# A change to a kernel

A Trainium2 kernel in raw Bass. Each change is traced through the code before it is run; then its result is given, and at the end why.

## The inputs

From the reference program:

~~~python
D_MODEL = 1024
BATCH = 1
SEQ = 256
DEPTH = 2
HEAD_DIM = 64
HGRN_WIDTH = D_MODEL // 4
HGRN_HEADS = HGRN_WIDTH // HEAD_DIM
HGRN_KEY_DIM = HEAD_DIM
HGRN_VAL_DIM = HEAD_DIM
HGRN_KEY_WIDTH = HGRN_HEADS * HGRN_KEY_DIM
HGRN_CHUNK = 64
ATTN_WIDTH = 3 * D_MODEL // 8
ATTN_HEADS = ATTN_WIDTH // HEAD_DIM
DILATED_PAIRS = ((128, 1), (512, 4), (2048, 16))
ATTN_BLOCK = 128
NUM_BUCKETS = 32
MAX_DISTANCE = 2048
SSM_WIDTH = D_MODEL - HGRN_WIDTH - ATTN_WIDTH
SSM_HEADS = SSM_WIDTH // HEAD_DIM
SSM_GROUPS = 2
SSM_STATE = 128
SSM_CONV = 4
SSM_CHUNK = 64
SSM_CONV_CH = SSM_WIDTH + 2 * SSM_GROUPS * SSM_STATE
MIX_WIDTH = HGRN_WIDTH + ATTN_WIDTH + SSM_WIDTH
IN_SIZES = (HGRN_KEY_WIDTH, HGRN_KEY_WIDTH, HGRN_WIDTH, HGRN_WIDTH, ATTN_WIDTH, ATTN_WIDTH, ATTN_WIDTH, SSM_WIDTH, SSM_CONV_CH, SSM_HEADS)
IN_COLS = 2 * HGRN_KEY_WIDTH + 2 * HGRN_WIDTH + 3 * ATTN_WIDTH + SSM_WIDTH + SSM_CONV_CH + SSM_HEADS
PEER_HEADS = 8
PEER_NKEYS = 128
PEER_DKEY = 128
def setup_inputs(seed=0):
    out = dict(first_inputs(seed))
    for name, value in second_inputs(seed + 1).items():
        if name != "x":
            out[name + "_2"] = value
    return out
def setup_inputs(seed=0):
    import zlib
    import numpy as np
    out = dict(_drawn_inputs(seed))
    spreads = {}
    factors = {'hgrn_norm_w': 5.056,
     'q_norm_w': 8.0,
     'k_norm_w': 8.0,
     'rel_bias': 2.783,
     'ssm_d': 4.402,
     'ffn_norm_w': 8.0,
     'ret_gn_2': 8.0,
     'sg_ln_2': 8.0,
     'norm_xa_2': 8.0,
     'norm_mem_2': 8.0,
     'norm_ffn_2': 3.745,
     'final_norm_2': 2.852}
    for name, (base, spread) in spreads.items():
        noise = np.random.default_rng([zlib.crc32(name.encode()), seed]).standard_normal(out[name].shape)
        drawn = base * np.exp(spread * noise) if base else spread * noise
        out[name] = jnp.asarray(drawn.astype(out[name].dtype))
    for name, factor in factors.items():
        out[name] = (out[name] * factor).astype(out[name].dtype)
    return out
~~~

## The kernel

This version passes the check below. Parts that the changes do not touch are left out, as marked.

~~~python
from collections import defaultdict
from contextlib import ExitStack, contextmanager
import numpy as np
import concourse.bass as bass
from concourse import mybir
ALU = mybir.AluOpType
ACT = mybir.ActivationFunctionType
AX = mybir.AxisListType
F32 = mybir.dt.float32
F32R = mybir.dt.float32r
U32 = mybir.dt.uint32
BF16 = mybir.dt.bfloat16
I32 = mybir.dt.int32
P = 128
T = 256
D = 1024
TT = T // P
KD = D // P
DEPTH = 2
# ... lines 20 to 23 left out
HG_HEADS, AT_HEADS, SS_HEADS = 4, 6, 6
# ... lines 25 to 30 left out
REL = T + P - 1
NKEYS, TOPK, PEER_HEADS = 128, 16, 8
HC = PEER_HEADS * 2
CHUNK = 64
SPANS = [32, 16, 8, 4, 2, 1]
# ... lines 36 to 43 left out
STAGES = 4
# ... lines 45 to 72 left out
HYBRID_BLOCKS = [
# ... lines 74 to 78 left out
MIX_ORDER = [(8, 0), (8, 1), (9, 0), (9, 1), (8, 2), (8, 3), (9, 2), (9, 3)]
FRONT = [(j, n) for j, block in enumerate(HYBRID_BLOCKS[:8]) for n in range(2 if block[4] == 256 else 4)] + MIX_ORDER
# ... lines 81 to 86 left out
def second_chunks():
    def keys(l, pair):
        return [((l, "k", pair, n), "xa_k_2", l, 4 * n, 4, 256 * pair, 256) for n in range(2)]
# ... lines 90 to 104 left out
        for half in range(2):
# ... lines 106 to 109 left out
        for half, n in ((0, 0), (0, 1), (1, 0), (1, 1), (0, 2), (0, 3), (1, 2), (1, 3)):
# ... lines 111 to 115 left out
        for half in range(2):
# ... lines 117 to 126 left out
        for half in range(2):
# ... lines 128 to 141 left out
HYBRID_PARAMS = {}
# ... lines 143 to 145 left out
N_HYBRID = sum(n for _, n in HYBRID_PARAMS.values())
# ... lines 147 to 153 left out
N_COMMON = 3 * P + 16
# ... lines 155 to 158 left out
    def __init__(self, before=None):
# ... lines 160 to 164 left out
        self.path, self.counts, self.layer = [], defaultdict(int), None
    def count(self, name=None, stream=None):
        counted = stream or self.own_name
        self.counts[counted] += 1
        if name:
            name = self.named(name)
            assert name not in self.steps.marks, name
            self.steps.marks[name] = (counted, [(loop, base[counted]) for loop, _, base in self.path],
                                      self.counts[counted])
        return self.steps.semaphores[counted], 16 if stream else 1
# ... lines 175 to 183 left out
        self.layer = None
# ... lines 185 to 200 left out
        semaphore = self.steps.semaphores[counted]
        if known is None:
            return semaphore, 1
        mine = {name: i for name, i, _ in self.path}
# ... lines 205 to 221 left out
    def at(self, name, back=0):
        if self.steps.known is None:
            return self.steps.semaphores["dma_start"], 1
        marks = self.steps.known.marks
        if self.named(name) in marks:
            return self.value(*marks[self.named(name)], back)
        last = [f"{name}@hybrid{DEPTH - 1}"]
        return self.value(*marks[next(k for k in (name, *last) if k in marks)], back)
    def mine(self, lag=0):
        loops = [(loop, base[self.own_name]) for loop, _, base in self.path]
        return self.value(self.own_name, loops, self.counts[self.own_name] - lag)
def constants():
    p = np.arange(P)[:, None]
    common = np.zeros((P, N_COMMON), np.float32)
# ... lines 236 to 256 left out
    for n, span in enumerate(MASKED):
        at = 2 * (T + P) + REL + n * P
# ... lines 259 to 262 left out
        at = h * (T + P)
# ... lines 264 to 266 left out
    at = 4 * (T + P)
# ... lines 268 to 272 left out
    return {"common": common, "hybrid_const": hybrid, "second_const": second}
def build(nc, dram, out, steps):
    ctx = ExitStack()
    with ctx:
# ... lines 277 to 283 stand in the diff
            pass
        HT_LO = sb("h_t_lo", [P, KD, T], F32R)
        with nc.sbuf_tensor("ring_lo", [P, RAW_SLOTS, CHUNK_SIZE], F32R) as RAW_LO:
# ... lines 287 to 289 left out
        COMMON = sb("common_sb", [P, N_COMMON])
        with nc.sbuf_tensor("hot_second0", [P, GROUP, 2, P], F32R) as HOT2_EVEN:
            pass
        with nc.sbuf_tensor("h_t_expert", [P, KD, T], F32R) as HT_EXPERT:
            pass
        PHASE = sb("phase_sb", [P, max(N_PHASE_CONST, KD * T)])
        HPAR = sb("hybrid_params", [P, N_HYBRID])
        LB = sb("lower", [P, 16])
        STAT = sb("stat", [P, 128])
        with nc.sbuf_tensor("one_hot", [P, 3072], F32) as ONE:
            pass
        with nc.sbuf_tensor("hot_first", [P, 2, GROUP, P], F32R) as HOT1, \
                nc.sbuf_tensor("hot_mask", [P, GROUP, P], BF16) as MASK:
            pass
        with nc.sbuf_tensor("out_hi", [P, OUT_SLOTS, D], F32R) as OUT_HI:
# ... lines 305 to 310 left out
        KEYS = sb("keys", [P, P])
        with nc.sbuf_tensor("out_lo", [P, OUT_SLOTS, D], F32R) as OUT_LO:
            pass
        HOT2_ODD = sb("hot_second1", [P, GROUP, 2, P], F32R)
        with nc.sbuf_tensor("hk_first", [P, T], F32) as HK_FIRST, nc.sbuf_tensor("hk_second", [P, T, 2], BF16) as HK_SECOND, \
                nc.sbuf_tensor("gate_parts", [P, T, 2], F32R) as PARTS:
# ... lines 317 to 319 left out
        with nc.sbuf_tensor("arena", [P, 32768 + STAGES * GROUP * 64], F32) as ARENA:
# ... lines 321 to 333 left out
        with nc.sbuf_tensor("held_lo", [P, HELD, 512], F32R) as HELD_LO:
            pass
        DOWN_HI, DOWN_LO = sb("down_hi", [P, 2, 2 * D], F32R), sb("down_lo", [P, 2, 2 * D], F32R)
        UP_HI, UP_LO = sb("up_hi", [P, 2, 2 * D], F32R), sb("up_lo", [P, 2, 2 * D], F32R)
        with nc.sbuf_tensor("held_hi", [P, HELD_SLOTS, 512], F32R) as HELD_HI:
            pass
        HT_HI = sb("h_t_hi", [P, KD, T], F32R)
        NUMBERS = sb("numbers", [P, P], BF16)
        PS = ctx.enter_context(nc.psum_tensor("ps", [P, 8, 512], F32))
# ... lines 343 to 388 left out
        (PQ, SC, SC2, CAND, EQ, TOPV, TOPI, TOPF, BESTI, KI, KF_, BESTV, OFF), end = carve(
            after_scr, PEER_HEADS * T, TT * HC * P, HC * P, *[PEER_HEADS * 256] * 2, *[HC * TOPK] * 3, P,
            2 * P, 2 * P, TT * P, TT * P)
        assert end <= GATES
        PQ = split(PQ, "p (h t) -> p h t", h=PEER_HEADS)
        SC = split(SC, "p (t c n) -> p t c n", t=TT, c=HC)
# ... lines 395 to 400 left out
        packed, at = [], 0
# ... lines 402 to 424 left out
        QKVG, ZG, GT, QKR, R, VN, YC = (split(a, "p (t n) -> p t n", t=TT) for a in (QKVG, ZG, GT, QKR, R, VN, YC))
# ... lines 426 to 461 left out
        def split_block(sp, l, j, n):
            before = next((i for i in range(j - 2, -1, -2) if (i, n) in FRONT), None)
            if before is not None:
                sp.e.wait_ge(*sp.at(f"h{before}c{n}_mm"))
            name, _, _, c0, w = HYBRID_BLOCKS[j]
            k, cols, slot = front_shape(j)[0], COLUMNS[name], 4 * (j % 2) + n
            ap = bass.AP(tensor=dram[name].tensor, offset=l * (D * cols) + k * n * P * cols + c0,
                         ap=[[cols, P], [P * cols, k], [1, w]])
            sp.e.dma_start(front_raw(j, n, RAW), ap).then_inc(*sp.count(f"h{j}c{n}_in", f"dma_w{slot}"))
        def front_high(a, *chunks):
            for j, n in chunks:
                g = FRONT.index((j, n))
                a.e.wait_ge(*a.at(f"h{j}c{n}_in"))
                if g >= FRONT_SLOTS:
                    a.e.wait_ge(*a.at("h{}c{}_mm".format(*FRONT[g - FRONT_SLOTS])))
                a.e.activation(front_hi(j, n), front_raw(j, n, RAW), ACT.Copy).then_inc(*a.count(f"h{j}c{n}_hi"))
        def front_low(v, *chunks):
            for j, n in chunks:
                v.e.wait_ge(*v.at(f"h{j}c{n}_hi"))
                v.e.tensor_tensor(front_raw(j, n, RAW_LO), front_raw(j, n, RAW), front_hi(j, n).bitcast(F32), ALU.subtract) \
                    .then_inc(*v.count(f"h{j}c{n}_lo"))
        def front_chunk(pe, j, n, tag, x, free=()):
            k, w = front_shape(j)
            pe.e.wait_ge(*pe.at(f"l1{k * n // 4}{tag}" if tag[0] == "@" else f"{tag}_l1{k * n // 4}"))
            pe.e.wait_ge(*pe.at(f"h{j}c{n}_lo"))
            for name in free:
                pe.e.wait_ge(*pe.at(name))
            hi, lo = front_hi(j, n), front_raw(j, n, RAW_LO)
            last = KD // k - 1
            if j in (0, 4, 5, 10, 11):
                for c in range(-(-w // P)):
                    cw = min(P, w - c * P)
                    for kc in range(k):
                        for i, (y, z) in enumerate(((hi, x[0]), (hi, x[1]), (lo, x[0]))):
                            m = pe.e.matmul(PS[0:cw, 2 * (j % 2) + c // 2, (c % 2) * T:(c % 2 + 1) * T],
                                            y[:, kc, c * P:c * P + cw], z[:, k * n + kc, :],
                                            start=n == 0 and c % 2 == 0 and kc == 0 and i == 0,
                                            stop=n == last and kc == k - 1 and i == 2, skip_group_check=True)
            else:
                for t in range(TT):
                    o = slice(t * P, (t + 1) * P)
                    for kc in range(k):
                        for i, (z, y) in enumerate(((x[0], hi), (x[0], lo), (x[1], hi))):
                            m = pe.e.matmul(PS[:, 2 * (j % 2) + t, 0:w], z[:, k * n + kc, o], y[:, kc, :],
                                            start=n == 0 and kc == 0 and i == 0, stop=n == last and kc == k - 1 and i == 2)
            m.then_inc(*pe.count(f"h{j}c{n}_mm"))
            if n == last:
                pe.mark(f"h{j}_mm")
# ... lines 510 to 518 left out
        def lead_high(a, b):
            a.e.wait_ge(*a.at(f"down_in{b}"))
            for j in range(2):
                a.e.wait_ge(*a.at(lead_slot_free(b, j)))
                a.e.activation(lead_slot(b, j), lead_raw(b, j, RAW), ACT.Copy).then_inc(*a.count(f"lead_hi{b}{j}"))
# ... lines 524 to 539 left out
        def peer_block(sp, which, b, slot, l, name=None):
# ... lines 541 to 561 left out
        def raw(which, slot):
# ... lines 563 to 575 left out
            return RING[:, b % 2, (2 + j) * D:(3 + j) * D]
        def enter_add(v, s, t, half):
            v.e.wait_ge(*v.at(f"out_last{t}{half}@hybrid{s - 1}"))
# ... lines 579 to 585 stand in the diff
            m.then_inc(*pe.count(f"t{t}{half}@in{s}"))
        def enter_scaled(v, s, weight, t, half):
            v.e.wait_ge(*v.at(f"t{t}{half}@in{s}"))
            w = weight[:, 4 * half:4 * half + 4].unsqueeze(2).broadcast_to([P, 4, P])
# ... lines 590 to 592 left out
        def enter_high(a, s, half):
            for t in range(TT):
                o = (slice(None), slice(4 * half, 4 * half + 4), slice(t * P, (t + 1) * P))
                a.e.wait_ge(*a.at(f"m{t}{half}@in{s}"))
                a.e.activation(HT_HI[o], HT[o], ACT.Copy).then_inc(*a.count(f"h{t}{half}@in{s}"))
        def enter_low(v, s, t, half):
            o = (slice(None), slice(4 * half, 4 * half + 4), slice(t * P, (t + 1) * P))
            v.e.wait_ge(*v.at(f"h{t}{half}@in{s}"))
            v.e.tensor_tensor(HT_LO[o], HT[o], HT_HI[o].bitcast(F32), ALU.subtract).then_inc(*v.count(f"l{t}{half}@in{s}"))
# ... lines 602 to 608 stand in the diff
            norm_rstd(v, f"in{s}")
            for t in range(TT):
                v.e.tensor_scalar(diagonal[:, t * P:(t + 1) * P], IDENT, STAT[:, 54 + t:55 + t], None, ALU.mult) \
                    .then_inc(*v.count(f"diagonal@in{s}" if t else None))
        def root_rows(pe, s, diagonal):
            pe.e.wait_ge(*pe.at(f"diagonal@in{s}"))
            pe.e.matmul(PS[:, 4, 0:T], ONES.broadcast_to([P, P]), diagonal, start=True, stop=True) \
                .then_inc(*pe.count(f"rows@in{s}"))
        def root_table(a):
            a.e.wait_ge(*a.mine())
            a.e.activation(STAT[:, 63:64], COMMON[:, 0:1], ACT.Sqrt).then_inc(*a.count())
        def spin(pe, n, bank):
            for _ in range(n):
                pe.e.matmul(PS[:, bank, 0:T], IDENT, COMMON[:, 0:T], start=True, stop=True)
# ... lines 623 to 647 left out
        def product_piece(pe, blocks, j, kind, n):
            _, _, k, _, w = blocks[j]
            W, bank = ring(j, k, w), 2 * (j % 2)
            for kc in range(k):
# ... lines 652 to 655 left out
                else:
                    cw = min(P, w - n * P)
                    m = pe.e.matmul(PS[0:cw, bank + n // 2, (n % 2) * T:(n % 2 + 1) * T], W[:, kc, n * P:n * P + cw],
# ... lines 659 to 667 stand in the diff
            for l in p.layers("hybrid", DEPTH):
                p.e.wait_ge(*p.at("hybrid_start"))
                p.e.wait_ge(*p.mine())
                p.e.tensor_tensor(LB[:, 15:16], COMMON[:, 0:1], COMMON[:, 0:1], ALU.add).then_inc(*p.count())
                if l == 0:
                    p.e.wait_ge(*p.at("bias_out"))
                    p.e.dma_start(HANK, bass.AP(tensor=bias_rows.tensor, offset=0,
                                                ap=[[1, P], [REL, AT_HEADS], [1, T]])) \
                        .then_inc(*p.count("hank_in", "dma_bias_in"))
                else:
                    p.e.wait_ge(*p.at("bias_kept@hybrid0"))
# ... lines 679 to 682 left out
                p.e.memset(RESET.rearrange("p (n s) -> p n s", s=CHUNK)[:, :, 1:], 1.0).then_inc(*p.count())
                p.e.memset(RESET.rearrange("p (n s) -> p n s", s=CHUNK)[:, :, 0:1], 0.0).then_inc(*p.count("reset"))
# ... lines 685 to 691 stand in the diff
                    lead_lows(p, sort)
                if l + 1 < DEPTH:
                    hybrid_params(p, l + 1)
                else:
                    p.e.dma_start(KEYS[:, 0:KD], bass.AP(tensor=dram["second_par"].tensor, offset=SECOND_PARAMS["norm_mix"][0],
                                                         ap=[[N_SECOND, P], [1, KD]])) \
                        .then_inc(*p.count(f"params@in{DEPTH}", "dma_params"))
        def hybrid_scalar(a, l):
            if l:
# ... lines 701 to 716 stand in the diff
            else:
                a.e.wait_ge(*a.at(f"x11@in{l}"))
            front_high(a, (0, 3), (1, 0), (1, 1), (2, 0), (2, 1))
# ... lines 720 to 725 left out
            for t in range(TT):
                a.e.activation(HV[:, t, :], PS[:, 2 + t, 0:HG_W], ACT.Copy, scale=STAT[:, 54 + t:55 + t]) \
                    .then_inc(*a.count("h1_ev" if t else None))
            a.e.wait_ge(*a.at("sum"))
            a.e.activation(RISE, SUM, ACT.Exp).then_inc(*a.count())
            a.e.wait_ge(*a.at("fall64"))
            a.e.activation(W64, W64, ACT.Exp, scale=-1.0).then_inc(*a.count("decay64"))
            def decay(span):
                w = DECAYED[span].rearrange("p (n i s) -> p n i s", i=2, s=span)
                a.e.wait_ge(*a.at(f"fall{span}"))
                for i in range(2):
                    a.e.activation(w[:, :, i, :], w[:, :, i, :], ACT.Exp, scale=2.0 * i - 1.0) \
                        .then_inc(*a.count(f"decay{span}" if i else None))
# ... lines 739 to 773 left out
            for s in (0, 64):
                a.e.activation(grams[s:s + 32, :, :, s + 32:s + 64],
                               PS[s:s + 32, 6:8, :].rearrange("p i (n t) -> p i n t", t=P)[:, :, :, s + 32:s + 64],
                               ACT.Copy).then_inc(*a.count("merge32" if s else None))
# ... lines 778 to 792 left out
            a.e.activation(HEADS, PS[:, 4, :], ACT.Copy).then_inc(*a.count())
# ... lines 794 to 820 left out
            a.e.activation(DT[0:SS_HEADS, 3, :], DT[0:SS_HEADS, 2, :], ACT.Exp).then_inc(*a.count())
            a.e.activation(STAT[0:SS_HEADS, 56:57], hpar("a_log")[0:SS_HEADS], ACT.Exp).then_inc(*a.count())
            a.e.wait_ge(*a.mine())
            a.e.activation(DT[0:SS_HEADS, 3, :], DT[0:SS_HEADS, 3, :], ACT.Ln, bias=1.0).then_inc(*a.count("dt_log"))
            for n in range(5):
                a.e.wait_ge(*a.at(f"pt{n}"))
                w = min(4, 18 - 4 * n) * P
                a.e.activation(PT.rearrange("p h k t -> p (h k t)")[:, n * 512:n * 512 + w], PS[:, PROB_BANKS[n], 0:w],
                               ACT.Copy).then_inc(*a.count(f"pt{n}_ev"))
# ... lines 830 to 835 left out
            for g in (1, 0):
                a.e.wait_ge(*a.at(f"dec{g}"))
                a.e.activation(DEC[:, 3 * g:3 * g + 3, :], DEC[:, 3 * g:3 * g + 3, :], ACT.Exp).then_inc(*a.count(f"dec_exp{g}"))
# ... lines 839 to 842 left out
            root_table(a)
            norm_high(a, "mx", PIECES[:2])
            front_high(a, (9, 0), (9, 1))
            a.e.wait_ge(*a.at("ss_ms"))
            a.e.activation(STAT[:, 24:28], STAT[:, 16:20], ACT.Sqrt).then_inc(*a.count("ss_sd"))
            front_high(a, (8, 2), (8, 3))
            norm_high(a, "mx", PIECES[2:])
            front_high(a, (9, 2), (9, 3))
            front_high(a, (10, 0))
            query_squares(8)
            norm_high(a, "n2", PIECES[:2])
# ... lines 854 to 870 stand in the diff
                a.e.wait_ge(*a.at(f"act_mm{b}"))
                a.e.activation(act_of(b), PS[:, act_bank(b), :], ACT.Gelu_apprx_tanh).then_inc(*a.count(f"act_ev{b}"))
            lead_high(a, LEAD_SPLIT[1])
            for b in range(LEAD):
# ... lines 875 to 877 left out
                if b == LEAD - 3:
                    a.e.wait_ge(*a.at("best_off"))
                    a.e.activation(BESTV, OFF, ACT.Exp).then_inc(*a.count("best_exp"))
# ... lines 881 to 889 left out
            def gates_high(s):
                if s // 2 >= STAGES and s % 2 == 0:
                    a.e.wait_ge(*a.at(f"late_out{s // 2 - STAGES}"))
                a.e.wait_ge(*a.at(f"sum{s}"))
                a.e.activation(gates_of(s), gate_sums(s, 0), ACT.Copy).then_inc(*a.count(f"high{s}"))
# ... lines 895 to 911 left out
            def high(which, slot, name):
                to = DOWN_HI if which == "down" else UP_HI
                a.e.activation(to[:, slot, :], raw(which, slot), ACT.Copy).then_inc(*a.count(name))
            def up_high(b, j):
# ... lines 916 to 920 left out
                a.e.activation(OUT_HI[:, out_slot(b, j), :], up_raw(b, j), ACT.Copy).then_inc(*a.count(f"up_hi{b}{j}"))
            for b in range(HELD):
                if b < STAGES:
                    a.e.wait_ge(*a.at(f"late_out{GROUPS_OF_TOKENS - STAGES + b}"))
                if b + 1 in SPLIT:
# ... lines 926 to 929 left out
                    a.e.activation(held_slot(b + 1), act_of(b + 1), ACT.Copy).then_inc(*a.count(f"held_hi{b + 1}"))
                    up_high(b + 1, 1)
                if b == HELD - 10:
                    a.e.activation(HT_EXPERT[:, :, :], HT[:, :, :], ACT.Copy).then_inc(*a.count("ht_hi"))
# ... lines 934 to 943 left out
            def coef_high(b, name):
                a.e.activation(COEF_HI[:, b, :], GELU[:, b, :], ACT.Copy).then_inc(*a.count(name))
# ... lines 946 to 982 left out
            coef_high(1, "coef_hi_last1")
        def hybrid_tensor(pe, l):
# ... lines 985 to 995 stand in the diff
                if (j, n) == (0, 3):
                    root_rows(pe, l, DIAGONAL)
                front_chunk(pe, j, n, f"@in{l}", (HT_HI, HT_LO), ["bias_sb@in0"] if l == 0 and j == 1 else ())
            pe.e.wait_ge(*pe.at(f"root@in{l}"))
            if l == 0:
                pe.e.wait_ge(*pe.at("hank_in"))
                for h in range(AT_HEADS):
# ... lines 1003 to 1005 left out
            def piece(j, n):
                free = [f"h{j - 2}_ev"] + (["pt4_ev"] if j == 7 else [])
                front_chunk(pe, j, n, f"@in{l}", (HT_HI, HT_LO), free if n == 0 else ())
# ... lines 1009 to 1018 left out
            def level(span, bank, free):
                pe.e.wait_ge(*pe.at(f"w{span}"))
# ... lines 1021 to 1159 left out
            for j, n in MIX_ORDER[:7]:
                if (j, n) == (9, 0):
                    mix_turn(pe, 1, "mix")
                front_chunk(pe, j, n, "mx", (HT_HI, HT_LO))
            query_turn(0)
            front_chunk(pe, *MIX_ORDER[7], "mx", (HT_HI, HT_LO))
            for j, n in QUERY_ORDER:
                if (j, n) == (10, 1):
                    query_turn(1)
                if (j, n) == (10, 2):
                    pe.e.wait_ge(*pe.at("n2_diagonal"))
                    pe.e.matmul(PS[:, 4, 0:T], ONES.broadcast_to([P, P]), DIAGONAL, start=True, stop=True) \
                        .then_inc(*pe.count("n2_rows"))
# ... lines 1173 to 1187 stand in the diff
                        at = 2 * D + j * D + half * 512
                        m = pe.e.matmul(PS[:, 2 * t + half, :], coefficients[:, t * P:(t + 1) * P],
# ... lines 1190 to 1323 left out
            enter_turn(pe, l + 1, 0, 0)
            out_before(1, 1)
# ... lines 1326 to 1331 stand in the diff
            v.e.tensor_tensor(LB[:, 0:2], LB[:, 6:8], LB[:, 8:10], ALU.add).then_inc(*v.count())
            v.e.wait_ge(*v.mine())
            v.e.reciprocal(LB[:, 0:2], LB[:, 0:2]).then_inc(*v.count())
            v.e.wait_ge(*v.mine())
            v.e.tensor_tensor(off, off, LB[:, 0:2].unsqueeze(1).broadcast_to([P, DEPTH, 2]), ALU.mult) \
                .then_inc(*v.count())
            v.e.wait_ge(*v.mine())
            v.e.tensor_tensor(LB[:, 10:12], LB[:, 6:8], LB[:, 6:8], ALU.subtract).then_inc(*v.count())
            v.e.tensor_tensor(LB[:, 12:14], LB[:, 6:8], LB[:, 8:10], ALU.add).then_inc(*v.count())
            v.e.wait_ge(*v.mine())
            v.e.tensor_tensor(LB[:, 12:14], LB[:, 12:14], LB[:, 6:8], ALU.subtract).then_inc(*v.count())
            v.e.wait_ge(*v.at("bias_mm@in0"))
        def hybrid_vector(v, l):
            def bc(ap, n):
                return ap.unsqueeze(2).broadcast_to([P, ap.shape[1], n])
# ... lines 1347 to 1354 left out
            if l:
                front_low(v, (0, 0))
# ... lines 1357 to 1363 stand in the diff
            enter_low(v, l, 1, 0)
            if l:
                enter_add(v, l, 0, 1)
# ... lines 1367 to 1373 stand in the diff
                front_low(v, (0, 2))
            enter_low(v, l, 0, 1)
            enter_low(v, l, 1, 1)
            enter_root(v, l, DIAGONAL)
            front_low(v, (0, 3), (1, 0))
            v.e.wait_ge(*v.at(f"rows@in{l}"))
            v.e.tensor_copy(ROOT, PS[:, 4, 0:T]).then_inc(*v.count(f"root@in{l}"))
            front_low(v, (1, 1))
            if l == 0:
                lower_bounds(v)
            v.e.tensor_copy(STAT[:, 0:2], LB[:, l * 2 + 10:l * 2 + 12]).then_inc(*v.count())
# ... lines 1385 to 1417 left out
            def fall(span, to):
                n = T // span
                b = SUM.rearrange("p (n s) -> p n s", n=n)
                v.e.tensor_tensor(to, b, b[:, :, span - 1:span].broadcast_to([P, n, 2 * span]), ALU.subtract) \
                    .then_inc(*v.count(f"fall{span}"))
# ... lines 1423 to 1440 left out
            for n, k in ((0, 1), (3, 2)):
                v.e.tensor_tensor(W128[:, :, n, :], W64[:, :, n, :],
                                  rise[:, :, k, CHUNK - 1:CHUNK].broadcast_to([P, 2, CHUNK]), ALU.mult) \
                    .then_inc(*v.count("w128" if n else None))
# ... lines 1445 to 1457 stand in the diff
            for n, span in enumerate(MASKED + [0]):
                at = 2 * (T + P) + REL + n * P
                mask = PHASE[:, at:at + P] if span else IDENT
                bank = 4 + 2 * (n % 2)
                v.e.wait_ge(*v.at(f"gram{span}"))
                v.e.wait_ge(*v.mine())
                v.e.tensor_copy(LB[:, 14:15], COMMON[:, 0:1]).then_inc(*v.count())
                v.e.copy_predicated(grams, mask.bitcast(U32).unsqueeze(1).broadcast_to([P, 8, P]),
                                    PS[:, bank:bank + 2, :].rearrange("p i (n t) -> p (i n) t", t=P)) \
                    .then_inc(*v.count(f"merge{span}"))
                front_low(v, FRONT[FRONT.index((3, 2)) + n])
# ... lines 1469 to 1478 left out
            v.e.tensor_reduce(STAT[:, 64:88], QKSQ.rearrange("p (n d) -> p n d", d=HEAD), AX.X, ALU.add).then_inc(*v.count())
# ... lines 1480 to 1521 left out
            v.e.tensor_reduce(STAT[:, 6:12], SCORE1, AX.X, ALU.max, negate=True).then_inc(*v.count())
# ... lines 1523 to 1530 left out
            v.e.tensor_reduce(STAT[:, 0:6], SCORE0, AX.X, ALU.max, negate=True).then_inc(*v.count("at_max"))
# ... lines 1532 to 1606 left out
            def group_squares(t):
# ... lines 1608 to 1614 left out
                v.e.tensor_reduce(STAT[:, 16 + 2 * t:18 + 2 * t], SQUARES[:, t, :].rearrange("p (g n) -> p g n", g=GROUPS),
                                  AX.X, ALU.add).then_inc(*v.count())
# ... lines 1617 to 1638 left out
            def add(j):
                v.e.wait_ge(*v.at(f"h{j}_mm"))
                for t in range(TT):
                    x = X[:, t, (j - 8) * 512:(j - 7) * 512]
# ... lines 1643 to 1645 left out
            front_low(v, (10, 0))
# ... lines 1647 to 1651 left out
            front_low(v, (10, 1))
            scaled_piece(v, "n2", (4, 6), norm, 0, 1)
            scaled_piece(v, "n2", (4, 6), norm, 1, 1)
# ... lines 1655 to 1665 stand in the diff
            v.e.wait_ge(*v.mine())
            v.e.tensor_tensor(HT[:, :, :], HT[:, :, :], ROOT.unsqueeze(1).broadcast_to([P, KD, T]), ALU.mult).then_inc(*v.count("ht"))
            for j in (10, 11):
                v.e.wait_ge(*v.at(f"h{j}_mm"))
                for b in range(2):
                    h = 4 * (j - 10) + 2 * b
                    v.e.tensor_tensor(PQ[:, h:h + 2, :], PS[:, 2 * (j % 2) + b, :].rearrange("p (h t) -> p h t", h=2), rows,
                                      ALU.mult).then_inc(*v.count(f"h{j}_ev" if b else None))
            v.e.wait_ge(*v.at("lead_ht_hi"))
            v.e.tensor_tensor(HT_HI[:, :, :], HT[:, :, :], HT_EXPERT[:, :, :].bitcast(F32), ALU.subtract) \
# ... lines 1676 to 1728 left out
            for b in range(HELD):
                if b + 1 in SPLIT:
                    up_low(b + 1, 0)
                    v.e.wait_ge(*v.at(f"held_hi{b + 1}"))
                    v.e.tensor_tensor(HELD_LO[:, b + 1, :], act_of(b + 1), held_slot(b + 1).bitcast(F32),
                                      ALU.subtract).then_inc(*v.count(f"held_lo{b + 1}"))
# ... lines 1735 to 1781 left out
        def top_keys(v, t):
            S = SC[:, t, :, :]
            v.e.wait_ge(*v.at(f"key_ev{t}"))
            def best(scores, spare, values, index, n, sort):
                v.e.wait_ge(*v.mine())
                v.e.tensor_copy(LB[:, 14:15], COMMON[:, 0:1]).then_inc(*v.count(sort))
# ... lines 1788 to 1790 left out
                v.e.tensor_copy(LB[:, 14:15], COMMON[:, 0:1]).then_inc(*v.count())
# ... lines 1792 to 1796 left out
                v.e.tensor_copy(LB[:, 14:15], COMMON[:, 0:1]).then_inc(*v.count())
# ... lines 1798 to 1800 left out
                v.e.tensor_copy(LB[:, 14:15], COMMON[:, 0:1]).then_inc(*v.count())
# ... lines 1802 to 1847 left out
            v.e.tensor_tensor(U1, C, ROW, ALU.subtract).then_inc(*v.count())
# ... lines 1849 to 1982 left out
        def raw_turn(pe, tag, added, half, banks, free=()):
# ... lines 1984 to 2002 left out
        def low_piece(v, tag, t, half, to=HT_LO):
# ... lines 2004 to 2007 left out
        def norm_low(v, tag, banks, weight, to=HT_LO):
# ... lines 2009 to 2016 left out
        def add_half(v, name, bank, half, last, first=None, rooted=False):
# ... lines 2018 to 2037 left out
        def second_pool(p):
            def params(l, name):
# ... lines 2040 to 2064 left out
        def second_scalar(a):
# ... lines 2066 to 2088 left out
            for l in range(DEPTH):
# ... lines 2090 to 2125 left out
                for j in MIXED:
# ... lines 2127 to 2152 left out
                    to, c0, func = ((QKVG, 0, ACT.Copy) if j == 6 else (QKVG, 512, ACT.Copy) if j == 7 else
# ... lines 2154 to 2257 left out
        def second_tensor(pe):
# ... lines 2259 to 2290 left out
            def keys(l, pair, n, free=()):
                channels((l, "k", pair, n), KEY_BANKS[l][pair], (MT_HI, MT_LO), free)
# ... lines 2293 to 2527 left out
        def second_vector(v):
# ... lines 2529 to 2580 left out
            for l in range(DEPTH):
# ... lines 2582 to 2639 left out
                if l == 0:
                    v.e.wait_ge(*v.at(done(0, "s", 2, 1)))
                    v.e.tensor_tensor(ABC[:, 2:4, :], PS[:, 2, :].rearrange("p (c t) -> p c t", c=2),
                                      ROOT.unsqueeze(1).broadcast_to([P, 2, T]), ALU.mult).then_inc(*v.count("ab0_ev"))
# ... lines 2644 to 2646 left out
                v.e.tensor_tensor(WSM, spar("sg_w").rearrange("p (g n) -> p g n", g=4),
                                  tri.unsqueeze(1).broadcast_to([P, 4, P]), ALU.mult).then_inc(*v.count())
# ... lines 2649 to 2666 left out
                for t in range(TT):
                    to = QKR[:, t, :].rearrange("p (g c n) -> p g c n", g=8, c=2)
# ... lines 2669 to 2712 left out
                for t in range(TT):
                    o = (slice(None), slice(0, 4), slice(t * P, (t + 1) * P))
                    v.e.wait_ge(*v.at(f"rr{l}_h{t}"))
                    v.e.tensor_tensor(BRANCH_LO[:, 2:6, t * P:(t + 1) * P], RT[o], BRANCH_HI[o].bitcast(F32),
                                      ALU.subtract).then_inc(*v.count(f"rr{l}_l{t}"))
# ... lines 2718 to 2737 left out
                def merged_low(half, *key):
                    upto(l, *key)
                    for t in range(TT):
                        o = (slice(None), slice(4 * half, 4 * half + 4), slice(t * P, (t + 1) * P))
                        v.e.wait_ge(*v.at(f"mg{l}_h{t}{half}"))
                        v.e.tensor_tensor(HT_LO[o], PS[:, MERGE_BANKS[half] + t, :].rearrange("p (k n) -> p k n", k=4),
                                          HT_HI[o].bitcast(F32), ALU.subtract).then_inc(*v.count(f"mg{l}_l{t}{half}"))
# ... lines 2745 to 2762 left out
                def softmax(h, *key):
# ... lines 2764 to 2766 left out
                    v.e.tensor_reduce(STAT[:, c:c + 2], PS[:, 4 + h, :].rearrange("p (t m) -> p t m", t=TT),
                                      AX.X, ALU.max, negate=True).then_inc(*v.count())
# ... lines 2769 to 2816 left out
                for n in range(D_FF // 256):
# ... lines 2818 to 2833 left out
                    v.e.tensor_tensor(wide(FF_LO[:, 2 * n:2 * n + 2, :]), FF[:, n % 2, :],
                                      wide(FF_HI[:, 2 * n:2 * n + 2, :]).bitcast(F32), ALU.subtract) \
                        .then_inc(*v.count(f"ff_lo{l}{n}"))
                for half in range(2):
# ... lines 2838 to 2840 left out
                    if l:
                        v.e.wait_ge(*v.at("final_in"))
                        v.e.wait_ge(*v.mine())
                        for t in range(TT):
                            o = slice(half * 512, (half + 1) * 512)
                            v.e.tensor_tensor(SCR[:, t, o], X[:, t, o], FINAL[:, o], ALU.mult).then_inc(*v.count())
                v.e.wait_ge(*v.mine())
# ... lines 2848 to 2856 stand in the diff
            eng.dma_start(LB[:, 0:4], dram["lower_bounds"]).then_inc(*sp.count("bias_in", "dma_const"))
# ... lines 2858 to 2864 stand in the diff
                        sp.e.wait_ge(*sp.at("hybrid_start"))
                        sp.e.dma_start(PHASE[:, 0:N_HYBRID_CONST], dram["hybrid_const"]) \
                            .then_inc(*sp.count("phase_in", "dma_const"))
                n = len(HYBRID_BLOCKS)
                for b in LOADS:
# ... lines 2870 to 2877 left out
                    for n in range(LATE_BY[i - 1] if i > 0 else 0, LATE_BY[i] if i >= 0 else 0):
                        sp.e.wait_ge(*sp.at(f"low{2 * n + 1}"))
                        sp.e.dma_start(late_gates[:, n * GROUP * 64:(n + 1) * GROUP * 64], ARENA[:, late_stage(n):late_stage(n) + GROUP * 64]) \
                            .then_inc(*sp.count(f"late_out{n}", f"dma_late{n % STAGES}"))
# ... lines 2882 to 2915 left out
        def _(eng):
# ... lines 2917 to 2919 left out
            p.e.tensor_tensor(LB[:, 15:16], COMMON[:, 0:1], COMMON[:, 0:1], ALU.add).then_inc(*p.count())
            p.e.wait_ge(*p.at("bias_sb@in0"))
            eng.dma_start(bias_rows, ONE[0:AT_HEADS, 0:REL]).then_inc(*p.count("bias_out", "dma_bias_out"))
# ... lines 2923 to 2925 left out
        def _(eng):
# ... lines 2927 to 2934 left out
            a.e.activation(SCR[:, 0, :], SCR[:, 0, :], ACT.Copy, scale=STAT[:, 54:55]).then_inc(*a.count("result0"))
        @block.tensor
        def _(eng):
            pe = Program(eng, "tensor", steps)
# ... lines 2939 to 2941 left out
            second_tensor(pe)
        @block.vector
# ... lines 2944 to 2956 stand in the diff
                hybrid_vector(v, l)
            second_vector(v)
            norm_rstd(v, "end")
            eng.tensor_scalar(SCR[:, 1, :], SCR[:, 1, :], STAT[:, 55:56], None, ALU.mult).then_inc(*v.count("result1"))
# ... lines 2961 to 2994 left out
def kernel(**inputs):
# ... lines 2996 to 2998 left out
    def program(steps):
        nc = bacc.Bacc("TRN2", target_bir_lowering=False, num_devices=1, dynamic_dma_scratch_size=4096)
        dram = {k: nc.dram_tensor(f"in_{k}", v.shape, F32, kind="ExternalInput").ap() for k, v in arrays.items()}
# ... lines 3002 to 3009 left out
~~~

## The check

Each version is built for the chip and then run in the instruction-level simulator with its race detector on. The run must end, and the outputs must be finite and agree with the reference within bounds. A version can fail by a data race, a semaphore race, a deadlock, NaN or inf, wrong values, a read of memory that it has not written, or a refusal by the build. The simulator fills memory that was never written with NaN and refuses most reads of bytes that still belong to an earlier tile.

## Change 1, to the kernel above

~~~diff
--- before.py
+++ after.py
@@ -277,7 +277,7 @@
         def sb(name, shape, dt=F32):
             return ctx.enter_context(nc.sbuf_tensor(name, shape, dt))
         for name in ("vector", "scalar", "tensor", "pool", *(f"dma_w{n}" for n in range(RAW_SLOTS)), "dma_down0", "dma_down1", "dma_up0",
-                     "dma_up1", "dma_start", "dma_const", "dma_params", "dma_bias_out", "dma_bias_in", "dma_out", "dma_spill", "dma_front0", "dma_front1", "dma_back", *(f"dma_late{n}" for n in range(STAGES))):
+                     "dma_up1", "dma_start", "dma_x", "dma_par", "dma_const", "dma_params", "dma_bias_out", "dma_bias_in", "dma_out", "dma_spill", "dma_front0", "dma_front1", "dma_back", *(f"dma_late{n}" for n in range(STAGES))):
             steps.semaphores[name] = ctx.enter_context(nc.semaphore(name))
         X = sb("x_res", [P, TT, D])
         with nc.sbuf_tensor("h_t", [P, KD, T], F32) as HT:
@@ -579,7 +579,7 @@
             x = X[:, t, half * 512:(half + 1) * 512]
             v.e.tensor_tensor(x, PS[:, 2 * t + half, :], x, ALU.add).then_inc(*v.count(f"x{t}{half}@in{s}"))
         def enter_turn(pe, s, t, half):
-            pe.e.wait_ge(*pe.at(f"x{t}{half}@in{s}" if s else "start_in"))
+            pe.e.wait_ge(*pe.at(f"x{t}{half}@in{s}" if s else "x_in@in0" if half else "start_in"))
             for k in range(4):
                 m = pe.e.transpose(PS[:, 4 + 2 * t + half, k * P:(k + 1) * P],
                                    X[:, t, half * 512 + k * P:half * 512 + (k + 1) * P], IDENT)
@@ -602,7 +602,7 @@
         def enter_squares(a, s, half):
             for t in range(TT):
                 o = slice(half * 512, (half + 1) * 512)
-                a.e.wait_ge(*a.at(f"x{t}{half}@in{s}" if s else "start_in"))
+                a.e.wait_ge(*a.at(f"x{t}{half}@in{s}" if s else "x_in@in0" if half else "start_in"))
                 a.e.activation(SCR[:, t, o], X[:, t, o], ACT.Square, accum_out=STAT[:, 44 + 2 * half + t:45 + 2 * half + t]) \
                     .then_inc(*a.count(f"in{s}_sq{t}{half}"))
         def enter_root(v, s, diagonal):
@@ -659,9 +659,10 @@
                                     HT[:, kc, :], start=kc == 0, stop=kc == k - 1)
             return m
         def hybrid_params(p, l):
-            p.e.dma_start(HPAR[:, :], bass.AP(tensor=dram["hybrid_par"].tensor, offset=l * (P * N_HYBRID),
-                                              ap=[[N_HYBRID, P], [1, N_HYBRID]])) \
-                .then_inc(*p.count(None, "dma_params"))
+            if l:
+                p.e.dma_start(HPAR[:, :], bass.AP(tensor=dram["hybrid_par"].tensor, offset=l * (P * N_HYBRID),
+                                                  ap=[[N_HYBRID, P], [1, N_HYBRID]])) \
+                    .then_inc(*p.count(None, "dma_params"))
             p.e.dma_start(KEYS[:, :], bass.AP(tensor=dram["sub_keys"].tensor, offset=l * (P * P),
                                               ap=[[P, P], [1, P]])).then_inc(*p.count(f"params@in{l}", "dma_params"))
         def hybrid_pool(p):
@@ -685,7 +686,7 @@
                 if l == 0:
                     p.e.wait_ge(*p.at("bias_ready"))
                     p.e.dma_start(bias_full, BIAS).then_inc(*p.count("bias_kept", "dma_bias_out"))
-                p.e.wait_ge(*p.at("key_mm1"))
+                p.e.wait_ge(*p.at("key_mm111"))
                 p.e.wait_ge(*p.mine())
                 p.e.tensor_tensor(LB[:, 15:16], COMMON[:, 0:1], COMMON[:, 0:1], ALU.add).then_inc(*p.count())
                 for sort in LOWS:
@@ -701,16 +702,20 @@
                 front_high(a, (0, 0), (0, 1))
             enter_high(a, l, 0)
             if l == 0:
-                a.e.wait_ge(*a.at("bias_mm@in0"))
-                a.e.activation(ONE[0:AT_HEADS, 0:REL], PS[0:AT_HEADS, 3, 0:REL], ACT.Copy).then_inc(*a.count("bias_sb@in0"))
-                a.e.wait_ge(*a.at("lower_off"))
-                a.e.activation(LB[:, 6:10], LB[:, 6:10], ACT.Exp).then_inc(*a.count("lower_exp"))
                 front_high(a, (0, 0), (0, 1))
             enter_squares(a, l, 0)
             front_high(a, (0, 2))
+            if l == 0:
+                a.e.wait_ge(*a.at("bias_mm@in0"))
+                a.e.activation(ONE[0:AT_HEADS, 0:REL], PS[0:AT_HEADS, 3, 0:REL], ACT.Copy).then_inc(*a.count("bias_sb@in0"))
+                a.e.wait_ge(*a.at("lower_off@in0"))
+                a.e.activation(LB[:, 6:10], LB[:, 6:10], ACT.Exp).then_inc(*a.count("lower_exp"))
             enter_squares(a, l, 1)
-            root_table(a)
+            if l:
+                root_table(a)
             enter_high(a, l, 1)
+            if l == 0:
+                root_table(a)
             norm_root(a, f"in{l}")
             if l == 0:
                 a.e.wait_ge(*a.at("bias_out"))
@@ -854,17 +859,19 @@
             front_high(a, (10, 1), (11, 0))
             query_squares(9)
             norm_high(a, "n2", PIECES[2:])
+            front_high(a, (11, 1))
             norm_root(a, "n2")
-            front_high(a, (11, 1), (10, 2), (10, 3), (11, 2), (11, 3))
+            front_high(a, (10, 2), (10, 3), (11, 2), (11, 3))
             a.e.wait_ge(*a.at("ht"))
             a.e.wait_ge(*a.at("h11_mm"))
             a.e.activation(HT_EXPERT[:, :, :], HT[:, :, :], ACT.Copy).then_inc(*a.count("lead_ht_hi"))
             for t in range(TT):
-                a.e.wait_ge(*a.at(f"key_mm{t}"))
-                for b in range(4):
-                    to = SC[:, t, :, :].rearrange("p (h c) n -> p h c n", c=2)[:, 4 * (b % 2):4 * (b % 2) + 4, b // 2, :]
-                    a.e.activation(to, PS[:, 4 - 4 * t + b, :].rearrange("p (h n) -> p h n", h=4), ACT.Copy) \
-                        .then_inc(*a.count(f"key_ev{t}" if b == 3 else None))
+                for group in range(2):
+                    for c in range(2):
+                        a.e.wait_ge(*a.at(f"key_mm{t}{c}{group}"))
+                        to = SC[:, t, :, :].rearrange("p (h c) n -> p h c n", c=2)[:, 4 * group:4 * group + 4, c, :]
+                        a.e.activation(to, PS[:, 4 - 4 * t + 2 * c + group, :].rearrange("p (h n) -> p h n", h=4), ACT.Copy) \
+                            .then_inc(*a.count(f"key_ev{t}" if c and group else None))
                 if t == 0:
                     lead_high(a, LEAD_SPLIT[0])
             def act_out(b):
@@ -985,11 +992,12 @@
             if l == 0:
                 enter_turn(pe, 0, 0, 0)
                 enter_turn(pe, 0, 1, 0)
+                spin(pe, 6, 2)
+            front_chunk(pe, 0, 0, f"@in{l}", (HT_HI, HT_LO), [f"x01@in{l}"] if l else ())
+            if l == 0:
                 pe.e.wait_ge(*pe.at("bias_in"))
                 pe.e.matmul(PS[0:AT_HEADS, 3, 0:REL], STAT[0:BUCKETS, 0:AT_HEADS], PHASE[0:BUCKETS, 0:REL], start=True,
                             stop=True).then_inc(*pe.count("bias_mm@in0"))
-                spin(pe, 4, 2)
-            front_chunk(pe, 0, 0, f"@in{l}", (HT_HI, HT_LO), [f"x01@in{l}"] if l else ())
             enter_turn(pe, l, 0, 1)
             enter_turn(pe, l, 1, 1)
             for j, n in FRONT[1:6]:
@@ -1173,15 +1181,21 @@
                 front_chunk(pe, j, n, "n2", (HT_HI, HT_EXPERT), [f"h{j - 2}_x1"] if n == 0 else ())
             pe.e.wait_ge(*pe.at("h10_ev"))
             pe.e.wait_ge(*pe.at(f"params@in{l}"))
-            for t in range(TT):
-                for h in range(PEER_HEADS):
-                    if t == 0 and h == PEER_HEADS // 2:
-                        pe.e.wait_ge(*pe.at("h11_ev"))
-                    for c in range(2):
-                        r = 64 * c
-                        m = pe.e.matmul(PS[:, 4 - 4 * t + 2 * c + h // 4, (h % 4) * P:(h % 4 + 1) * P],
-                                        PQ[r:r + 64, h, t * P:(t + 1) * P], KEYS[r:r + 64, :], start=True, stop=True)
-                m.then_inc(*pe.count(f"key_mm{t}"))
+            def keys(t, group, c):
+                r = 64 * c
+                for h in range(4 * group, 4 * group + 4):
+                    m = pe.e.matmul(PS[:, 4 - 4 * t + 2 * c + group, (h % 4) * P:(h % 4 + 1) * P],
+                                    PQ[r:r + 64, h, t * P:(t + 1) * P], KEYS[r:r + 64, :], start=True, stop=True)
+                m.then_inc(*pe.count(f"key_mm{t}{c}{group}"))
+            keys(0, 0, 0)
+            keys(0, 0, 1)
+            keys(1, 0, 0)
+            pe.e.wait_ge(*pe.at("h11_ev"))
+            keys(0, 1, 0)
+            keys(0, 1, 1)
+            keys(1, 0, 1)
+            keys(1, 1, 0)
+            keys(1, 1, 1)
             def out_half(b, coefficients, j, first):
                 for t in range(TT):
                     for half in range(2):
@@ -1326,6 +1340,14 @@
             enter_turn(pe, l + 1, 1, 0)
             out_last(0, 1)
             out_last(1, 1)
+        def lower_offsets(v):
+            v.e.wait_ge(*v.at("bias_in"))
+            raw = LB[:, 0:4].rearrange("p (l c) -> p l c", l=DEPTH)
+            off = LB[:, 6:10].rearrange("p (l c) -> p l c", l=DEPTH)
+            v.e.tensor_tensor(LB[:, 12:14], LB[:, 0:2], LB[:, 2:4], ALU.max).then_inc(*v.count())
+            v.e.wait_ge(*v.mine())
+            v.e.tensor_tensor(off, raw, LB[:, 12:14].unsqueeze(1).broadcast_to([P, DEPTH, 2]), ALU.subtract) \
+                .then_inc(*v.count("lower_off@in0"))
         def lower_bounds(v):
             off = LB[:, 6:10].rearrange("p (l c) -> p l c", l=DEPTH)
             v.e.wait_ge(*v.at("lower_exp"))
@@ -1357,7 +1379,7 @@
                 enter_add(v, l, 0, 0)
                 front_low(v, (0, 1))
                 enter_add(v, l, 1, 0)
-            v.e.wait_ge(*v.at(f"params@in{l}"))
+            v.e.wait_ge(*v.at(f"params@in{l}" if l else "par_in"))
             enter_scaled(v, l, weight, 0, 0)
             enter_scaled(v, l, weight, 1, 0)
             enter_low(v, l, 0, 0)
@@ -1367,7 +1389,11 @@
                 enter_add(v, l, 1, 1)
             v.e.memset(XB[:, :, 0:3], 0.0).then_inc(*v.count("hybrid_start"))
             v.e.tensor_scalar(STAT[:, 57:58], hpar("q_norm"), HEAD ** -0.5, None, ALU.mult).then_inc(*v.count("q_scale"))
-            front_low(v, *([(0, 2)] if l else [(0, 0), (0, 1)]))
+            if l:
+                front_low(v, (0, 2))
+            else:
+                front_low(v, (0, 0), (0, 1))
+                lower_offsets(v)
             enter_scaled(v, l, weight, 0, 1)
             enter_scaled(v, l, weight, 1, 1)
             if l == 0:
@@ -1445,13 +1471,14 @@
             front_low(v, (2, 2))
             for span in SPANS[1:-1]:
                 fall(span, DECAYED[span].rearrange("p (n s) -> p n s", s=2 * span))
-            front_low(v, (2, 3))
             v.e.wait_ge(*v.at("phase_in"))
             for span in SPANS[:-1]:
                 w, q, k = (a.rearrange("p (n i s) -> p n i s", i=2, s=span) for a in (DECAYED[span], flat_q, flat_k))
                 v.e.wait_ge(*v.at(f"decay{span}"))
                 v.e.tensor_tensor(w[:, :, 0, :], w[:, :, 0, :], k[:, :, 0, :], ALU.mult).then_inc(*v.count())
                 v.e.tensor_tensor(w[:, :, 1, :], w[:, :, 1, :], q[:, :, 1, :], ALU.mult).then_inc(*v.count(f"w{span}"))
+                if span == SPANS[0]:
+                    front_low(v, (2, 3))
             front_low(v, (3, 0), (3, 1))
             grams = GRAM.rearrange("p (n t) -> p n t", t=P)
             v.e.wait_ge(*v.at("merge32"))
@@ -1655,11 +1682,12 @@
             front_low(v, (11, 0))
             low_piece(v, "n2", 0, 1, HT_EXPERT)
             low_piece(v, "n2", 1, 1, HT_EXPERT)
+            front_low(v, (11, 1))
             norm_rstd(v, "n2")
             for t in range(TT):
                 v.e.tensor_scalar(DIAGONAL[:, t * P:(t + 1) * P], IDENT, STAT[:, 54 + t:55 + t], None, ALU.mult) \
                     .then_inc(*v.count("n2_diagonal" if t else None))
-            front_low(v, (11, 1), (10, 2), (10, 3))
+            front_low(v, (10, 2), (10, 3))
             v.e.wait_ge(*v.at("n2_rows"))
             v.e.tensor_copy(ROOT, PS[:, 4, 0:T]).then_inc(*v.count())
             front_low(v, (11, 2), (11, 3))
@@ -2848,9 +2876,16 @@
         @block.sync
         def _(eng):
             sp = Program(eng, "sync", steps)
-            eng.dma_start(X[:, :, :], dram["x"].rearrange("b (t p) d -> p (b t) d", p=P)) \
-                .then_inc(*sp.count(None, "dma_start"))
-            eng.dma_start(COMMON[:, :], dram["common"]).then_inc(*sp.count("start_in", "dma_start"))
+            rows_in = dram["x"].rearrange("b (t p) d -> p (b t) d", p=P)
+            eng.dma_start(COMMON[:, :], dram["common"]).then_inc(*sp.count(None, "dma_start"))
+            eng.dma_start(X[:, :, 0:512], rows_in[:, :, 0:512]).then_inc(*sp.count("start_in", "dma_start"))
+            sp.layer = "hybrid0"
+            eng.dma_start(HPAR[:, :], bass.AP(tensor=dram["hybrid_par"].tensor, offset=0, ap=[[N_HYBRID, P], [1, N_HYBRID]])) \
+                .then_inc(*sp.count("par_in", "dma_par"))
+            split_block(sp, 0, 0, 0)
+            eng.dma_start(X[:, :, 512:D], rows_in[:, :, 512:D]).then_inc(*sp.count("x_in@in0", "dma_x"))
+            split_block(sp, 0, 0, 1)
+            sp.layer = None
             eng.dma_start(PHASE[0:BUCKETS, 0:REL], dram["hybrid_const"][0:BUCKETS, 2 * (T + P):2 * (T + P) + REL]) \
                 .then_inc(*sp.count(None, "dma_const"))
             eng.dma_start(STAT[0:BUCKETS, 0:AT_HEADS], dram["rel_bias"]).then_inc(*sp.count(None, "dma_const"))
@@ -2858,7 +2893,7 @@
             for l in sp.layers("hybrid", DEPTH):
                 for j in range(len(HYBRID_BLOCKS)):
                     for n in range(4):
-                        if (j, n) in FRONT:
+                        if (j, n) in FRONT and (l or (j, n) not in FRONT[:2]):
                             split_block(sp, l, j, n)
                     if j == 1:
                         sp.e.wait_ge(*sp.at("bias_mm@in0"))
@@ -2944,13 +2979,6 @@
         def _(eng):
             v = Program(eng, "vector", steps)
             v.e.memset(ONES, 1.0).then_inc(*v.count("ones"))
-            v.e.wait_ge(*v.at("bias_in"))
-            raw = LB[:, 0:4].rearrange("p (l c) -> p l c", l=DEPTH)
-            off = LB[:, 6:10].rearrange("p (l c) -> p l c", l=DEPTH)
-            v.e.tensor_tensor(LB[:, 12:14], LB[:, 0:2], LB[:, 2:4], ALU.max).then_inc(*v.count())
-            v.e.wait_ge(*v.mine())
-            v.e.tensor_tensor(off, raw, LB[:, 12:14].unsqueeze(1).broadcast_to([P, DEPTH, 2]), ALU.subtract) \
-                .then_inc(*v.count("lower_off"))
             v.e.wait_ge(*v.at("start_in"))
             v.e.tensor_copy(NUMBERS[:, :], IOTA).then_inc(*v.count())
             for l in v.layers("hybrid", DEPTH):
~~~

### Trace

1. Hunks in order.
   - Semaphores `dma_x` and `dma_par` are added.
   - `enter_turn` and `enter_squares`: half 1 of layer 0 waits `x_in@in0`.
   - `hybrid_params`: HPAR is loaded by pool only for l=1.
   - Pool waits `key_mm111`.
   - Scalar: bias copy, `lower_exp` and `root_table` move in layer 0. `(11, 1)` moves before `norm_root`. Key evacuation has four waits per t.
   - Tensor: the bias matmul (bank 3) moves behind `front_chunk(0, 0)`, and spin is 6 in bank 2. Key matmuls are regrouped in banks 0 to 7.
   - Vector: `lower_offsets` moves into layer 0, with a wait on `par_in`. `(2, 3)` and `(11, 1)` low parts move.
   - Sync: COMMON, X in halves, HPAR and two ring chunks are issued first. The loop skips those two chunks at l=0.

2. Start of sync. `dma_start` gets COMMON and X[:, :, 0:512], so `start_in` means 32, the full count of both. The Trainium skill (DMA page) says only the full increment means landed data; 32 with two DMAs in flight is exactly that. HPAR is alone on `dma_par` (16) and X[:, :, 512:D] alone on `dma_x` (16). The chunks use `slot = 4 * (j % 2) + n`, that is `dma_w0` and `dma_w1`, with `before` None for j=0. The loop condition `(l or (j, n) not in FRONT[:2])` drops exactly (0,0) and (0,1), so each is loaded once in layer 0.

3. Are the names found? `sp.layer = "hybrid0"` makes the marks for `par_in` and `h0c0_in` carry the layer, and vector and scalar look them up in layer hybrid0. Names holding `@` are already crossed between layers: pool waits `bias_sb@in0` outside the loop while scalar marks it inside. `x_in@in0` and `lower_off@in0` have that form. `start_in` is marked with no layer and falls to the bare name in `at`. The body of `named` is left out; these uses agree with it.

4. Who reads X half 1 before it lands? `enter_turn(pe, 0, t, 1)` and `enter_squares(a, 0, 1)` wait `x_in@in0`. Vector's later residual adds come after `enter_scaled(.., 0, 1)` and `enter_scaled(.., 1, 1)`, which wait `t01@in0` and `t11@in0`, increments of tensor after its own wait. Half 0 waits `start_in`, which also covers IDENT. Closed.

5. HPAR. The vector waits `par_in` before `enter_scaled` and `q_norm`. Scalar's printed `hpar("a_log")` read comes far behind `m00@in0`, which vector signals after `par_in`. The l=1 rewrite by pool follows `key_mm111`, behind vector's `h11_ev`. `dma_params` now counts 16 for KEYS at l=0, then 48 at l=1. Tensor's wait for 16 precedes `key_mm111`, and pool issues the l=1 DMAs after that, so no other DMA can fill the 16.

6. Deadlock at the front of layer 0?
   - Tensor: turns 00 and 10, spin, then chunk (0,0) waits `l10@in0` and `h0c0_lo`.
   - Vector: `enter_scaled` 00 and 10, `enter_low` twice, `hybrid_start`, `front_low` (0,0),(0,1), then `lower_offsets`.
   - Scalar: `enter_high(0)`, `front_high` (0,0),(0,1), squares of half 0, (0,2), and only then `bias_mm@in0`.

   Behind `enter_high(0)`, `h0c0_hi` needs only the early DMA. So `h0c0_lo` comes, chunk (0,0) runs, then the bias matmul. Scalar then waits `lower_off@in0`, which vector gives after `bias_in`. Vector next waits `t01@in0`, which tensor gives after the bias matmul. Sync waits `bias_mm@in0` after j=1, when chunks (0,0) to (1,n) are already issued. No cycle.

7. Bank 3 and bank 2. Chunk (0,0) writes bank 0 only (256 channels in two halves of the bank). Spin is in bank 2, bias in bank 3. The first j=1 chunk writes banks 2 and 3 and waits `bias_sb@in0` through `free`, after scalar's read. The operand STAT[0:32, 0:6] is overwritten by `tensor_copy(STAT[:, 0:2], ...)` only after `lower_bounds`, which ends on `v.at("bias_mm@in0")`. PHASE is reloaded after the same mark.

8. `bias_in` on `dma_const` is 48. The vector wait now comes after `hybrid_start`, so the `phase_in` DMA might be issued before vector passes it. Can phase increments stand in for the 48? That DMA is behind `bias_mm@in0`, which tensor signals after waiting 48 itself. The first three have landed by then, so the wait is already satisfied by them alone. Closed.

9. `lower_offsets` reads LB[:, 0:4], writes 12:14, waits `mine`, and writes 6:10. Scalar's Exp waits for it, and `lower_bounds` waits `lower_exp`. The pool scratch is column 15 and the vector scratch column 14; no overlap.

10. `root_table` at l=0 follows `enter_high(a, 0, 1)` and still does `a.mine()`, so the squares are complete before `norm_root`. Its write is STAT column 63, clear of 44 to 47.

11. Key matmuls. Bank is `4 - 4 * t + 2 * c + group`; the former `2 * c + h // 4` is the same map. Run: (t,g,c) = 000→bank 4, 001→6, 100→bank 0, then after `h11_ev` 010→5, 011→7, 101→2, 110→1, 111→3. Bank 0 before `h11_ev`: its reader was the j=10 evacuation (banks 0 and 1), behind `h10_ev`. Banks 2 and 3 are j=11 and are first written after `h11_ev`. Heads 0 to 3 of PQ are from j=10, so early reads are written data. Bank 4 held the rows; vector copied ROOT before `h10_ev`.

12. Could two row tiles share a bank? c=0 uses rows 0 to 63 and c=1 rows 64 to 127, but each bank has one c. Scalar waits names t,c,group: 000, 010, 001, 011, then 100, 110, 101, 111. Each wait guards the bank being read, `2 * c + group`, while tensor is in others. The SC destination is `4 * group`, `c`, equal to the former b split. `key_ev{t}` is marked at c=group=1, the last. `key_mm111` is tensor's last, so pool's KEYS overwrite follows all eight groups. Users of `key_mm0` or `key_mm1` in omitted lines cannot be seen.

13. `(11, 1)` earlier. Scalar's high part precedes `norm_root`, and vector's low part precedes `norm_rstd`. Tensor needs `n2_diagonal` only at (10,2), with chunks (10,0), (10,1), (11,0) possibly ahead, whose highs and lows are all issued earlier. A slot wait on an older chunk is thus met without the diagonal. `QUERY_ORDER` is omitted; scalar's order is consistent with this.

14. `(2, 3)` later. Vector now does it after `phase_in` and `decay32`. `phase_in` needs `hybrid_start` and `bias_mm@in0`, both past. `decay32` needs `fall32`, issued before. A cycle needs scalar to wait before `decay(32)` for something that comes only at or behind the low part of `(2, 3)`, such as `h2c3_mm` or `h2_mm`; those scalar lines (739-773) are left out. `level(32)` on tensor waits `w32`, which is signalled before `(2, 3)` low, so either tensor order works with it.

15. Forecast. No printed line gives a fault. The riskiest new access is the write of bank 0 by `keys(1, 0, 0)` ahead of `h11_ev`, closed by `pe.e.wait_ge(*pe.at("h10_ev"))`. What remains is the unseen scalar order around `decay(32)` and any unseen user of the renamed marks. A pass is expected.

Verdict before the run: it passes the check (chance of passing: 80 in 100).

### Result

The version passed the check. It also gave the right result on a Trainium2 chip.

## Why change 1 passed

A near version failed with a semaphore race:

~~~text
SemaphoreRace: DVE (I-19563) waits for semaphore $117 dma_x >= 16, which can be met by SP (I-54) (incremented it to 16) and also by SP (I-56) (incremented it to 32): on hardware the wait may pass after either.
~~~

From that version to this one:

~~~diff
--- before.py
+++ after.py
@@ -278,5 +278,5 @@
             return ctx.enter_context(nc.sbuf_tensor(name, shape, dt))
         for name in ("vector", "scalar", "tensor", "pool", *(f"dma_w{n}" for n in range(RAW_SLOTS)), "dma_down0", "dma_down1", "dma_up0",
-                     "dma_up1", "dma_start", "dma_x", "dma_const", "dma_params", "dma_bias_out", "dma_bias_in", "dma_out", "dma_spill", "dma_front0", "dma_front1", "dma_back", *(f"dma_late{n}" for n in range(STAGES))):
+                     "dma_up1", "dma_start", "dma_x", "dma_par", "dma_const", "dma_params", "dma_bias_out", "dma_bias_in", "dma_out", "dma_spill", "dma_front0", "dma_front1", "dma_back", *(f"dma_late{n}" for n in range(STAGES))):
             steps.semaphores[name] = ctx.enter_context(nc.semaphore(name))
         X = sb("x_res", [P, TT, D])
@@ -2882,5 +2882,5 @@
             sp.layer = "hybrid0"
             eng.dma_start(HPAR[:, :], bass.AP(tensor=dram["hybrid_par"].tensor, offset=0, ap=[[N_HYBRID, P], [1, N_HYBRID]])) \
-                .then_inc(*sp.count("par_in", "dma_x"))
+                .then_inc(*sp.count("par_in", "dma_par"))
             split_block(sp, 0, 0, 0)
             eng.dma_start(X[:, :, 512:D], rows_in[:, :, 512:D]).then_inc(*sp.count("x_in@in0", "dma_x"))
~~~

The place most easily broken is the vector engine's read of HPAR in layer 0. Sync now issues HPAR, the first ring chunk and `X[:, :, 512:D]` with no wait among HPAR and X, so both can be in flight. The line that keeps this right is `.then_inc(*sp.count("par_in", "dma_par"))`: `dma_par` receives only HPAR's 16, and `x_in@in0` is the only increment of `dma_x`.

In the near version `par_in` was counted on `dma_x`. HPAR brought it to 16 and the X half to 32, and the vector engine waited `dma_x >= 16`. The message gives exactly those values; I-54 is likely HPAR's DMA, I-56 likely the X half's, and I-19563 likely the wait for `par_in` before `enter_scaled`. The rule is in the message and on the Trainium skill's DMA page: increments of two in-flight DMAs on one semaphore can together reach a wait for the first one's count, so HPAR may be partly stale.

`start_in` also shares a semaphore between two DMAs, COMMON and the first X half, but the printed waits ask for the total of 32. The moved bias matmul is safe too: its bank 3 is next written by block 1, whose chunks wait `bias_sb@in0` in layer 0.

The trace in hindsight. The forecast was right. Step 2 decided it: HPAR "alone on `dma_par` (16)" and the X half alone on `dma_x` (16); step 5 placed the `par_in` wait.

Step 7 is false in "bank 0 only (256 channels in two halves of the bank)". The code issues (0, 2) and (0, 3), and FRONT gives a 256-wide block only 2 chunks, so block 0 is not 256 wide. By the input sizes it is likely 512, four pieces in banks 0 and 1. Banks 2 and 3 stay clear either way.

Step 3 guessed at `named`; steps 12, 13 and 14 leaned on left-out lines, step 14 also for `fall(32)`, since the printed loop is `SPANS[1:-1]`. The pass settles these doubts for the checker, and the chip run gave the right result.

To carry over. When a change issues start-up loads without waits between them, list every DMA on each semaphore and every value waited for: a wait for less than the total issued in flight needs a semaphore of its own, unless each increment that it does not count is ordered after the wait or after the increments that it counts.
